# A change to a kernel

A Trainium2 kernel in raw Bass. Each change is traced through the code before it is run; then its result is given, and at the end why.

## The inputs

From the reference program:

~~~python
D_MODEL = 1024
BATCH = 1
SEQ = 4096
DEPTH = 1
DEC_BATCH = 8
DEC_SEQ = 4
PAST_LEN = 4096
PAGE_SIZE = 128
D_ATTN = D_MODEL // 2
D_RNN = D_MODEL // 2
D_MIX = D_ATTN + D_RNN
HEAD_DIM = 64
N_HEADS = D_ATTN // HEAD_DIM
N_KV_HEADS = 2
N_IDX_HEADS = 8
IDX_HEAD_DIM = 32
TOPK_MAX = 256
Q_BLOCK = 128
ROPE_THETA = 10000.0
CONV_WIDTH = 4
RG_BLOCKS = 8
RG_BLOCK_W = D_RNN // RG_BLOCKS
RG_C = 8.0
N_GROUPS = 4
EXPERTS_PER_GROUP = 8
N_EXPERTS = N_GROUPS * EXPERTS_PER_GROUP
TOP_K_IN_GROUP = 2
D_EXPERT = 256
MOE_BLOCK = 128
NORM_EPS = 1e-6
D_Q = N_HEADS * HEAD_DIM
D_KV = N_KV_HEADS * HEAD_DIM
D_IQ = N_IDX_HEADS * IDX_HEAD_DIM
SPLITS = (D_Q, D_KV, D_KV, D_IQ, IDX_HEAD_DIM, N_IDX_HEADS, D_RNN, D_RNN)
D_IN = D_Q + 2 * D_KV + D_IQ + IDX_HEAD_DIM + N_IDX_HEADS + 2 * D_RNN
kernel_name = 'hymba_dsa_rglru_hmoe_step'
~~~

The reference program's inputs, by name, type and shape:

~~~text
x_prompt: float32 [1, 4096, 1024]
x_sample: float32 [8, 4, 1024]
cache_k: float32 [1, 320, 128, 2, 64]
cache_v: float32 [1, 320, 128, 2, 64]
cache_idx_k: float32 [1, 320, 128, 32]
state_conv: float32 [1, 8, 3, 512]
state_rglru: float32 [1, 8, 512]
page_table: int32 [8, 32]
c_prompt: float32 [1, 1024]
c_sample: float32 [8, 1024]
ada_w: float32 [1, 1024, 6144]
ada_b: float32 [1, 6144]
norm1_g: float32 [1, 1024]
w_in: float32 [1, 1024, 2088]
conv_w: float32 [1, 4, 512]
conv_b: float32 [1, 512]
rg_wa: float32 [1, 8, 64, 64]
rg_ba: float32 [1, 512]
rg_wx: float32 [1, 8, 64, 64]
rg_bx: float32 [1, 512]
rg_lambda: float32 [1, 512]
attn_out_g: float32 [1, 512]
rnn_out_g: float32 [1, 512]
w_out: float32 [1, 1024, 1024]
norm2_g: float32 [1, 1024]
router_grp_w: float32 [1, 1024, 4]
router_grp_b: float32 [1, 4]
router_exp_w: float32 [1, 1024, 32]
router_exp_b: float32 [1, 32]
exp_w_gate: float32 [1, 32, 1024, 256]
exp_w_up: float32 [1, 32, 1024, 256]
exp_w_down: float32 [1, 32, 256, 1024]
final_g: float32 [1024]
~~~

## The kernel

This version passes the check below. Parts that the changes do not touch are left out, as marked.

~~~python
import math
from contextlib import ExitStack, contextmanager
import numpy as np
import concourse.bass as bass
from concourse import mybir
F32 = mybir.dt.float32
BF16 = mybir.dt.bfloat16
I32 = mybir.dt.int32
U32 = mybir.dt.uint32
ALU = mybir.AluOpType
ACT = mybir.ActivationFunctionType
AX = mybir.AxisListType
ds = bass.ds
P = 128
D = 1024
DC = D // P
SEQ = 4096
PT = SEQ // P
T = PT + 1
NS, DECQ = 8, 4
SR = NS * DECQ
NTOK = T * P
NH, NKV, HD = 8, 2, 64
G = NH // NKV
IH, ID = 8, 32
RN = 512
RC = RN // P
# ... lines 28 to 30 left out
TOPK = 256
PAGE = 128
PAST = 4096
NEG = -3.0e38
DROP = -1.0e30
CUT = 512
# ... lines 37 to 40 left out
def wait(e, sem, v):
    if not (isinstance(v, int) and v <= 0):
        e.wait_ge(sem, v)
@contextmanager
def phase_semaphore(nc, name):
    sem = nc.alloc_semaphore(name)
    yield sem
    nc.clear_and_free_semaphores([sem])
@contextmanager
def phase_end(nc):
    yield
    nc.all_engine_barrier()
class Chain:
    def __init__(self, e, sem):
        self.e, self.sem, self.n = e, sem, 0
    def link(self, ins):
# ... lines 57 to 62 stand in the diff
def rms_scale(v, ch, out, ssq, width, k):
    at = 1 if width == D else 2
    ch.link(v.tensor_tensor(out, ssq, k[:, at:at + 1], ALU.mult))
    ch.link(v.tensor_tensor(out, out, k[:, 3:4], ALU.add))
    return v.tensor_tensor(out, out, k[:, 0:1], ALU.pow)
def phase_ada(nc, A, S):
    with ExitStack() as ctx:
        ctx.enter_context(phase_end(nc))
        sb = lambda n, s, d=F32: ctx.enter_context(nc.sbuf_tensor(n, s, d))
        pb = lambda n, s: ctx.enter_context(nc.psum_tensor(n, s, F32))
        R = 1 + NS
        c = sb("ada_c", [R, D]); sg = sb("ada_sg", [R, D]); sc = sb("ada_sc", [R, D])
        cT = sb("ada_cT", [P, DC, R])
        w = sb("ada_w_sb", [P, 2, DC, CUT])
        mod = sb("ada_mod", [R, 6 * D]); bias = sb("ada_bias", [R, 6 * D])
        gain = sb("ada_gain", [R, 2, D])
        zero = sb("ada_zero", [P, D])
        pT = pb("ada_pT", [P, DC, 16]); pm = pb("ada_pm", [P, 2, CUT])
        s = {n: ctx.enter_context(phase_semaphore(nc, "ada_" + n)) for n in
             ("c_loaded", "sig", "silu", "transposed", "cT", "product", "summed", "gains", "zeroed", "stored", "own")}
# ... lines 83 to 85 left out
        with nc.Block() as block:
            @block.sync
            def _(e):
                e.dma_start(c[0:1, :], A["c_prompt"]).then_inc(s["c_loaded"], 16)
                e.dma_start(c[1:R, :], A["c_sample"]).then_inc(s["c_loaded"], 16)
                for n in range(NW):
                    wait(e, s["product"], n - 1)
                    e.dma_start(w[:, n % 2], wv[:, :, n * CUT:(n + 1) * CUT]).then_inc(w_loaded[n % 2], 16)
                e.wait_ge(s["gains"], 2)
                e.dma_start(S["mod"], mod[:, :]).then_inc(s["stored"], 16)
                e.wait_ge(s["zeroed"], 1)
                e.dma_start(S["xs"][SR:P, :], zero[SR:P, :]).then_inc(s["stored"], 16)
                e.dma_start(S["attn"][PT * P + SR:NTOK, :], zero[0:P - SR, 0:RN]).then_inc(s["stored"], 16)
                e.dma_start(S["xs"][0:SR, :], A["x_sample"].rearrange("n t d -> (n t) d")).then_inc(s["stored"], 16)
                for k in range(RC):
                    e.dma_start(S["rnnT"][k, :, SEQ + SR:NTOK], zero[:, 0:P - SR]).then_inc(s["stored"], 16)
                e.wait_ge(s["stored"], 16 * (4 + RC))
# ... lines 103 to 106 left out
            def _(e):
                e.dma_start(bias[:, :], A["ada_b"].partition_broadcast(R) if False else A["ada_b"][0:1, :].to_broadcast([R, 6 * D])).then_inc(s["c_loaded"], 16)
                e.dma_start(gain[:, 0, :], A["norm1_g"][0:1, :].to_broadcast([R, D])).then_inc(s["c_loaded"], 16)
# ... lines 110 to 113 left out
            def _(e):
# ... lines 115 to 120 left out
                for n in range(NW):
                    e.wait_ge(s["product"], n + 1)
                    at = slice(n * CUT, (n + 1) * CUT)
# ... lines 124 to 141 left out
def load_mods(e, S, sem, pr, sa, which):
    n = 0
    for k, m in enumerate(which):
        at = slice(m * D, (m + 1) * D)
# ... lines 146 to 152 left out
def phase_project(nc, A, S):
    with ExitStack() as ctx:
        ctx.enter_context(phase_end(nc))
        sb = lambda n, s, d=F32: ctx.enter_context(nc.sbuf_tensor(n, s, d))
        pb = lambda n, s: ctx.enter_context(nc.psum_tensor(n, s, F32))
# ... lines 158 to 200 left out
        with nc.Block() as block:
            @block.sync
            def _(e):
# ... lines 204 to 206 left out
                def body(st, par):
# ... lines 208 to 219 left out
                    if valid(t):
# ... lines 221 to 232 left out
                        if isinstance(t, int):
                            dst = [S["xrT"][:, :, t * P:(t + 1) * P], S["ygT"][:, :, t * P:(t + 1) * P]]
                        else:
                            dst = [S[k].rearrange("c p (t n) -> c p t n", n=P)[:, :, ds(t, 1), :].rearrange("c p o n -> c p (o n)") for k in ("xrT", "ygT")]
# ... lines 237 to 239 left out
                        dst = S["iq_parts"][tile:tile + 3 * ID, :] if isinstance(t, int) else S["iq_parts"][ds(tile, 3 * ID), :]
                        dst = dst.rearrange("(k r) (a j n) -> j r k a n", k=3, a=2, j=4)
# ... lines 242 to 249 left out
            def stored(e, t, q):
# ... lines 251 to 281 left out
                            e.sem_inc(s["tick"], 1)
# ... lines 283 to 289 left out
            def _(e):
                def body(st, par):
# ... lines 292 to 322 left out
                    if valid(t):
# ... lines 324 to 328 left out
                        else:
                            at = ds(t * P, P) if not isinstance(t, int) else slice(t * P, (t + 1) * P)
# ... lines 331 to 340 left out
            def _(e):
# ... lines 342 to 352 left out
                def body(st, par):
                    t = st
                    if valid(t):
# ... lines 356 to 363 left out
                        for kv in range(NKV):
                            src = zz[:, kv * 256:(kv + 1) * 256].rearrange("p (h a d) -> p h a d", h=G, a=2)
                            dst = qr[:, par, :, kv, :].rearrange("p g (a d) -> p g a d", a=2)
# ... lines 367 to 428 left out
def phase_setup(nc, A, S):
    own = nc.alloc_semaphore("identity_steps")
    with nc.Block() as block:
        @block.gpsimd
        def _(e):
            for k, value in enumerate((-0.5, 1.0 / D, 1.0 / RN, EPS)):
                e.memset(S["norm_k"][:, k:k + 1], value)
            e.memset(S["ident"][:, :], 0.0).then_inc(own, 1)
            e.wait_ge(own, 1)
            e.affine_select(out=S["ident"][:, :], in_=S["ident"][:, :], compare_op=ALU.not_equal, fill=1.0, base=0,
                            pattern=[[-1, P]], channel_multiplier=1).then_inc(own, 1)
            e.wait_ge(own, 2)
def phase_attend(nc, A, S):
    with ExitStack() as ctx:
        ctx.enter_context(phase_end(nc))
        sb = lambda n, s, d=F32: ctx.enter_context(nc.sbuf_tensor(n, s, d))
        pb = lambda n, s: ctx.enter_context(nc.psum_tensor(n, s, F32))
        Q = sb("at_q", [P, NH, P])
        IQH = sb("at_iq_stack", [P, 2, 2, IH, P], BF16)
        QUERY_PARTS = ((0, 0, 1, 1), (0, 2, 1, 2)); KEY_PARTS = ((0, 1, 0, 1), (2, 0, 2, 1))
        r = sb("at_relu", [P, 2, CUT])
        sc = sb("at_score", [P, SEQ])
        cum = sb("at_cum", [P, SEQ])
        high = cum[:, :].bitcast(BF16)[:, 0:SEQ]; byte1 = cum[:, :].bitcast(BF16)[:, SEQ:2 * SEQ]
        byte0 = sb("at_byte0", [P, SEQ], BF16)
        eq = sb("at_eq", [P, SEQ], BF16); drop = sb("at_drop", [P, SEQ], BF16)
        causal = sb("at_causal", [P, 4, CUT])
# ... lines 456 to 472 stand in the diff
        def steps(e, body, restart=None):
            def at(t):
                return (t, t // 4, t % 4) if 0 <= t < PT else None
            body(at(0), None, None, None, 0)
            for g in range(GROUPS):
                for k in (range(4 * g, 4 * g + 4) if g == 0 else (4 * g,)):
                    body(at(k + 1), at(k), at(k - 1), k - 2 if k >= 2 else None, (k + 1) % 2)
                if g == 0:
# ... lines 481 to 488 left out
                body(at(k + 1), at(k), at(k - 1), k - 2, (k + 1) % 2)
            body(None, None, at(PT - 1), PT - 2, 1)
# ... lines 491 to 496 left out
        with nc.Block() as block:
            @block.sync
            def _(e):
                e.dma_start(causal[:, :, :], A["causal_tab"].rearrange("p (a n) -> p a n", a=4)).then_inc(s["setup"], 16)
                e.wait_ge(s["zeroed"], 1)
                def stack(to, source, table, sem):
                    for a, parts in enumerate(table):
                        for b, part in enumerate(parts):
                            e.dma_start(to(slice(32 * b, 32 * b + 32), a), source(slice(32 * b, 32 * b + 32), part)).then_inc(sem, 16)
# ... lines 506 to 517 stand in the diff
                        if not isinstance(t, int) or t >= 2:
                            wait(e, s["dot"], 8 * chunks(g, i) - 8 * (g + 1 if not isinstance(i, int) or i else g))
                        wait(e, s["iq"], STACKED * t)
                        first = t * 3 * ID if isinstance(t, int) else t * (3 * ID)
                        src = S["iq_parts"][first:first + 3 * ID, :] if isinstance(t, int) else S["iq_parts"][ds(first, 3 * ID), :]
                        half = IQH[:, par, :, :, :] if isinstance(par, int) else IQH[:, ds(par, 1), :, :, :].rearrange("p o a h n -> p (o a) h n")
                        stack(lambda rows, a: half[rows, a, :, :].rearrange("p h n -> p (h n)"),
                              lambda rows, part: src[ID * part:ID * part + ID, :], QUERY_PARTS, s["iq"])
                    if done is not None:
                        store(done)
                    if counted:
                        src = spilled(counted[0], 0, 4)
                        for kv in range(NKV):
                            if attended:
                                _, g, i = attended
                                wait(e, s["qk"], 8 * chunks(g, i) + (kv + 1) * G * (g + 1))
                            rows = slice(HD * kv, HD * kv + HD)
                            e.dma_start(Q[rows, kv * G:(kv + 1) * G, :], src[rows]).then_inc(s["q%d" % kv], 16)
                steps(e, body)
                store(PT - 1)
                e.wait_ge(s["stored"], 16 * PT)
            @block.gpsimd
            def _(e):
                e.memset(Q[:, :, :], 0.0).then_inc(s["zeroed"], 1)
# ... lines 542 to 586 stand in the diff
                ident = S["ident"][:, :]
                e.wait_ge(s["keys_stacked"], STACKED)
                def body(scored, counted, attended, done, par):
                    nkI = scored[1] + 1 if scored else 0
                    nkA = attended[1] + 1 if attended else 0
                    baseI = 8 * chunks(*scored[1:]) if scored else 0
                    baseA = 8 * chunks(*attended[1:]) if attended else 0
                    def half(a, h):
# ... lines 595 to 597 left out
                    def dot(h, c):
                        n = h * nkI + c
                        if n == 0:
                            e.wait_ge(s["iq"], STACKED * (scored[0] + 1))
                        wait(e, s["relu"], baseI + n - 1)
                        for a in range(2):
                            last = e.matmul(pD[:, n % 2, :], half(a, h), keys[:, a, c * CUT:(c + 1) * CUT], start=a == 0, stop=a == 1)
                        last.then_inc(s["dot"], 1)
                    def logits(tile, h, c):
# ... lines 607 to 609 left out
                        wait(e, s["ttr"], 8 * chunks(*tile[1:]) + m - 1)
                        e.matmul(pS[:, m % 2, :], Q[:, h, :], KT[:, c * CUT:(c + 1) * CUT], start=True, stop=True).then_inc(s["qk"], 1)
                    def flip_round(h, c):
                        m = h * nkA + c
                        e.wait_ge(s["exp"], baseA + m + 1)
                        wait(e, s["evac"], baseA + m - 1)
                        for j in range(4):
                            last = e.transpose(pT[:, m % 2, j * P:(j + 1) * P], sm[:, h % 2, c * CUT + j * P:c * CUT + (j + 1) * P], ident)
                        last.then_inc(s["tr"], 1)
                    def values(m):
# ... lines 620 to 641 stand in the diff
            @block.vector
            def _(e):
                ch = Chain(e, s["own"])
                e.wait_ge(s["setup"], 16)
                rest = sm[:, 0, :]
                ch.link(e.tensor_copy(eq[:, :], IKT[:, :]))
                ch.link(e.tensor_tensor(rest, IKT[:, :], eq[:, :], ALU.subtract))
                ch.link(e.tensor_copy(drop[:, :], rest))
                ch.link(e.tensor_tensor(byte0[:, :], rest, drop[:, :], ALU.subtract))
                e.sem_inc(s["keys_split"], 1)
                e.wait_ge(s["keys_stacked"], STACKED)
                def masked(i):
                    return causal[:, i, :] if isinstance(i, int) else causal[:, ds(i, 1), :].rearrange("p o n -> p (o n)")
                def body(scored, counted, attended, done, par):
                    nkI = scored[1] + 1 if scored else 0
                    nkA = attended[1] + 1 if attended else 0
                    baseI = 8 * chunks(*scored[1:]) if scored else 0
                    baseA = 8 * chunks(*attended[1:]) if attended else 0
                    def add(h, c):
                        n = h * nkI + c
                        at = sc[:, c * CUT:(c + 1) * CUT]
                        t = scored[0]
                        w = IW[:, t, h:h + 1] if isinstance(t, int) else IW[:, ds(t, 1), h:h + 1].rearrange("p o h -> p (o h)")
# ... lines 665 to 671 stand in the diff
                            e.wait_ge(s["acc"], baseI + n - nkI + 1)
                            e.scalar_tensor_tensor(at, r[:, n % 2, :], w, at, ALU.mult, ALU.add).then_inc(s["acc"], 1)
                    def mask_scores():
                        e.wait_ge(s["acc"], baseI + 8 * nkI)
                        at = sc[:, (nkI - 1) * CUT:nkI * CUT]
                        ch.link(e.tensor_tensor(at, at, masked(scored[2]), ALU.add))
                        e.sem_inc(s["scored"], 1)
                    def read_logits(tile, h, c):
                        nk = tile[1] + 1
                        base, m = 8 * chunks(*tile[1:]), h * nk + c
                        if c == 0 and h > 0:
                            wait(e, s["tr"], base + (h - 1) * nk)
                        elif c == 0 and attended:
                            wait(e, s["tr"], base - nkA)
# ... lines 686 to 792 stand in the diff
    with ExitStack() as ctx:
        ctx.enter_context(phase_end(nc))
        ctx.enter_context(nc.allow_non_contiguous_dma(reason="a few vectors laid along the partitions"))
        sb = lambda n, s, d=F32: ctx.enter_context(nc.sbuf_tensor(n, s, d))
        pb = lambda n, s: ctx.enter_context(nc.psum_tensor(n, s, F32))
        x = sb("rc_x", [P, 2, 3 + SEQ]); yg = sb("rc_yg", [P, 2, SEQ]); xw = sb("rc_xw", [P, 2, NS, 3 + DECQ])
        xs = sb("rc_xs", [P, 2, SR]); ys = sb("rc_ys", [P, 2, SR])
        wa = sb("rc_wa", [P, RC, P]); wx = sb("rc_wx", [P, RC, P])
# ... lines 801 to 808 left out
        names = "zeroed params chunk0 chunk1 conv gates r_done i_done a_done u_done ratio root inner tanh mult y_done stored act_own own pool_own consts softplus e1".split()
        s = {n: ctx.enter_context(phase_semaphore(nc, "rc_" + n)) for n in names}
        segs = [(c, k) for c in range(RC) for k in range(3)]
        L = lambda k: SEG if k < 2 else SR
# ... lines 813 to 816 left out
        with nc.Block() as block:
            @block.sync
            def _(e):
# ... lines 820 to 831 left out
                def load(c):
                    q, sem = c % 2, s[f"chunk{c % 2}"]
                    e.dma_start(x[:, q, 3:], S["xrT"][c, :, 0:SEQ]).then_inc(sem, 16)
                    e.dma_start(yg[:, q, :], S["ygT"][c, :, 0:SEQ]).then_inc(sem, 16)
                    e.dma_start(ys[:, q, :], S["ygT"][c, :, SEQ:SEQ + SR]).then_inc(sem, 16)
                    e.dma_start(xs[:, q, :], S["xrT"][c, :, SEQ:SEQ + SR]).then_inc(sem, 16)
                    for j in range(3):
                        e.dma_start(xw[:, q, :, j], A["state_conv"][0, :, j, c * P:(c + 1) * P].rearrange("q p -> p q")).then_inc(sem, 16)
                load(0)
                load(1)
                for c in range(RC):
                    q = c % 2
                    at = slice(c * P, (c + 1) * P)
                    for k in range(3):
                        e.wait_ge(s["y_done"], 3 * c + k + 1)
                        dst = slice(k * SEG, k * SEG + L(k))
# ... lines 848 to 912 left out
            def _(e):
# ... lines 914 to 951 left out
                for n, (c, k) in enumerate(segs):
# ... lines 953 to 973 left out
                    else:
                        at = lambda ap, j: ap[:, 0:l].rearrange("p (q t) -> p q t", t=DECQ)[:, :, j]
# ... lines 976 to 981 left out
def phase_mix(nc, A, S):
    with ExitStack() as ctx:
        ctx.enter_context(phase_end(nc))
        ctx.enter_context(nc.allow_non_contiguous_dma(reason="a few vectors laid along the partitions"))
        sb = lambda n, s, d=F32: ctx.enter_context(nc.sbuf_tensor(n, s, d))
        pb = lambda n, s: ctx.enter_context(nc.psum_tensor(n, s, F32))
# ... lines 988 to 998 left out
        pT = pb("mx_pT", [P, RC, P]); pss = pb("mx_pss", [P, 1]); pab = pb("mx_pab", [P, 2, CUT]); pTh = pb("mx_pTh", [P, DC, P])
# ... lines 1000 to 1291 left out
def phase_sample(nc, A, S):
    SL = PAST // P
    QP_ = PAGE // SL
    NK = PAST + DECQ
    NR = NH * DECQ
    with ExitStack() as ctx:
        ctx.enter_context(phase_end(nc))
        ctx.enter_context(nc.allow_non_contiguous_dma(reason="a few vectors laid along the partitions"))
        sb = lambda n, s, d=F32: ctx.enter_context(nc.sbuf_tensor(n, s, d))
        pb = lambda n, s: ctx.enter_context(nc.psum_tensor(n, s, F32))
# ... lines 1302 to 1309 left out
        row = sb("sa_row", [SR, NK]); junk = sb("sa_junk", [SR, NK], BF16); eq = sb("sa_eq", [SR, NK], BF16); cum = sb("sa_cum", [SR, NK]); drop = sb("sa_drop", [SR, NK])
        cand = sb("sa_cand", [SR, 1], I32); flip = sb("sa_flip", [SR, 1], I32); cnt = sb("sa_cnt", [SR, 1]); need = sb("sa_need", [SR, 1]); m1 = sb("sa_m1", [SR, 1])
# ... lines 1312 to 1324 left out
        with nc.Block() as block:
            @block.sync
            def _(e):
# ... lines 1328 to 1345 left out
                for q in range(NS):
                    e.wait_ge(s["o"], q + 1)
                    for kv in range(NKV):
                        dst = S["attn"][PT * P + DECQ * q:PT * P + DECQ * (q + 1), kv * 256:(kv + 1) * 256].rearrange("t (g d) -> g t d", g=G)
# ... lines 1350 to 1371 left out
            def _(e):
# ... lines 1373 to 1376 left out
                for c in range(8):
                    e.wait_ge(s["rows_T"], c + 1)
                    dst = row[:, 0:PAST].rearrange("r (p l) -> r l p", l=SL)[:, 4 * c:4 * c + 4, :]
# ... lines 1380 to 1453 left out
            def _(e):
# ... lines 1455 to 1479 left out
                def count(op, value):
                    ch.link(e.tensor_scalar(junk[:, :], row[:, :], value, None, op, ALU.add, accum_out=cnt[:, :]))
# ... lines 1482 to 1526 left out
                    e.tensor_reduce(dp[:, :], lgt[:, :, :].rearrange("p l r -> p r l"), AX.X, ALU.add).then_inc(s["dsum"], 1)
# ... lines 1528 to 1555 left out
        sb = lambda n, s, d=F32: ctx.enter_context(nc.sbuf_tensor(n, s, d))
# ... lines 1557 to 1608 left out
def phase_experts(nc, A, S):
    with ExitStack() as ctx:
        ctx.enter_context(phase_end(nc))
        sb = lambda n, s, d=F32: ctx.enter_context(nc.sbuf_tensor(n, s, d))
        pb = lambda n, s: ctx.enter_context(nc.psum_tensor(n, s, F32))
        FC = FE // P
# ... lines 1615 to 1617 left out
        pT = pb("ex_pT", [P, DC, P]); pg = pb("ex_pg", [P, CUT]); pu = pb("ex_pu", [P, CUT]); pH = pb("ex_pH", [P, FC, P]); pY = pb("ex_pY", [P, 2, CUT])
# ... lines 1619 to 1654 left out
                        e.sem_inc(s["tick"], 1)
# ... lines 1656 to 1667 left out
                            e.sem_inc(s["tick"], 1)
# ... lines 1669 to 1671 left out
                        e.sem_inc(s["tick"], 1)
# ... lines 1673 to 1768 left out
        sb = lambda n, s, d=F32: ctx.enter_context(nc.sbuf_tensor(n, s, d))
# ... lines 1770 to 1839 left out
                            e.sem_inc(s["tick"], 1)
# ... lines 1841 to 1899 left out
    for name, shape, dtype in (
            ("ident", [P, P], F32), ("norm_k", [P, 4], F32),
            ("IW", [P, T, IH], F32),
            ("newT", [P, 2, SR], F32),
            ("BASE", [P, NE], F32),
            ("META", [P, T, 6], F32),
            ("IOTA", [P, NE], F32), ("IOTAI", [P, NE], I32), ("DEC8", [P, EG], F32), ("DECI", [P, EG], I32),
            ("DEST", [P, 2, T], I32), ("TOK", [P, NB], I32), ("WIDX", [P, NB], I32)):
        S[name] = nc.alloc_sbuf_tensor("keep_" + name, shape, dtype)
# ... lines 1909 to 1911 left out
        for name, shape in (("KT", [P, SEQ]), ("IKT", [P, SEQ]), ("V", [P, PT, P])):
# ... lines 1913 to 1933 left out
    arrays, A, S = {}, {}, {}
# ... lines 1935 to 1938 left out
    for name, shape, _ in _OUT:
        S[name] = nc.dram_tensor(f"out_{name}", shape, F32, kind="ExternalOutput").ap()
    for name, shape, dtype in _SCRATCH:
        S[name] = nc.dram_tensor(f"scratch_{name}", shape, dtype, kind="Internal").ap()
# ... lines 1943 to 1945 left out
~~~

## The check

Each version is built for the chip and then run in the instruction-level simulator with its race detector on. The run must end, and the outputs must be finite and agree with the reference within bounds. A version can fail by a data race, a semaphore race, a deadlock, NaN or inf, wrong values, a read of memory that it has not written, or a refusal by the build. The simulator fills memory that was never written with NaN and refuses most reads of bytes that still belong to an earlier tile.

## Change 1, to the kernel above

~~~diff
--- before.py
+++ after.py
@@ -57,6 +57,12 @@
         self.n += 1
         ins.then_inc(self.sem, 1)
         self.e.wait_ge(self.sem, self.n)
+    def then(self, ins):
+        self.n += 1
+        ins.then_inc(self.sem, 1)
+    def ready(self):
+        if self.n:
+            self.e.wait_ge(self.sem, self.n)
     def restart(self):
         self.e.sem_clear(self.sem)
         self.n = 0
@@ -456,17 +462,25 @@
         sm = sb("at_sm", [P, 2, SEQ]); PTs = sb("at_pt_sb", [P, 2, CUT])
         cand = sb("at_cand", [P, 1], I32); flip = sb("at_flip", [P, 1], I32); flipf = sb("at_flipf", [P, 1]); cnt = sb("at_cnt", [P, 1])
         need = sb("at_need", [P, 1]); sgn = sb("at_sgn", [P, 1]); low = sb("at_low", [P, 1]); tau = sb("at_tau", [P, 1]); found1 = sb("at_found", [P, 1])
-        mx = sb("at_mx", [P, SEQ // CUT]); m1 = sb("at_m1", [P, 1]); negm = sb("at_negm", [P, NH])
-        den = sb("at_den", [P, NH, SEQ // CUT]); dsum = sb("at_dsum", [P, 1]); rden = sb("at_rden", [P, NH])
-        out = sb("at_out", [P, RN])
+        mx = sb("at_mx", [P, SEQ // CUT]); negm = sb("at_negm", [P, NH])
+        den = sb("at_den", [P, NH, SEQ // CUT]); dsum = sb("at_dsum", [P, NH]); rden = sb("at_rden", [P, NH])
+        raw = sb("at_raw", [P, NH, HD]); out = sb("at_out", [P, NH, HD])
         pD = pb("at_pD", [P, 2, CUT]); pS = pb("at_pS", [P, 2, CUT]); pT = pb("at_pT", [P, 2, CUT]); pO = pb("at_pO", [P, 2, CUT])
         KT, IKT, V, IW = S["KT"], S["IKT"], S["V"], S["IW"]
         keys = IKT[:, :].bitcast(BF16).rearrange("p (a n) -> p a n", a=2)
         key_parts = (eq, drop, byte0)
-        names = "setup zeroed keys_split keys_stacked iq q0 q1 dot relu acc scored split_high split_low own qk ttr rowmax exp tr evac pvc out_ready kept stored tick".split()
+        names = "setup zeroed keys_split keys_stacked iq q0 q1 dot relu acc scored split_high split_low own qk ttr rowmax exp tr evac pvc raw out_ready kept stored tick".split()
         s = {n: ctx.enter_context(phase_semaphore(nc, "at_" + n)) for n in names}
         GROUPS = PT // 4
         STACKED = 16 * 8
+        FIRST = 5
+        PLAN = [[("high", b) for b in range(25, 19, -1)],
+                [("high", b) for b in range(19, 15, -1)] + [("next", 1)],
+                [("mid", b) for b in range(7, 1, -1)],
+                [("mid", b) for b in (1, 0)] + [("next", 0), ("low", 7)],
+                [("low", b) for b in range(6, 0, -1)],
+                [("low", 0), ("ties", 0)],
+                [], []]
         UNIT = 1.0 / 1024
         def chunks(g, i):
             return i * (g + 1) + 2 * g * (g + 1)
@@ -506,12 +520,12 @@
                 e.wait_ge(s["keys_split"], 1)
                 stack(lambda rows, a: keys[rows, a, :], lambda rows, part: key_parts[part][rows, :], KEY_PARTS, s["keys_stacked"])
                 def store(t):
-                    e.wait_ge(s["out_ready"], 8 * t + 8)
+                    e.wait_ge(s["out_ready"], t + 1)
                     if isinstance(t, int):
                         dst = S["attn"][t * P:(t + 1) * P, :]
                     else:
                         dst = S["attn"].rearrange("(t p) m -> p t m", p=P)[:, ds(t, 1), :].rearrange("p o m -> p (o m)")
-                    e.dma_start(dst, out[:, :]).then_inc(s["stored"], 16)
+                    e.dma_start(dst, out[:, :, :].rearrange("p h d -> p (h d)")).then_inc(s["stored"], 16)
                 def body(scored, counted, attended, done, par):
                     if scored:
                         t, g, i = scored
@@ -542,45 +556,42 @@
             @block.scalar
             def _(e):
                 def body(scored, counted, attended, done, par):
-                    def exp(tile, h, c):
-                        t, g, i = tile
+                    def relu(h, c):
+                        t, g, i = scored
+                        base, n = 8 * chunks(g, i), h * (g + 1) + c
+                        e.wait_ge(s["dot"], base + n + 1)
+                        wait(e, s["acc"], base + n - 1)
+                        e.activation(r[:, n % 2, :], pD[:, n % 2, :], ACT.Relu).then_inc(s["relu"], 1)
+                    def exp(h, c):
                         if c == 0:
-                            e.wait_ge(s["rowmax"], 8 * t + h + 1)
+                            e.wait_ge(s["rowmax"], 8 * attended[0] + h + 1)
                         row = sm[:, h % 2, c * CUT:(c + 1) * CUT]
-                        e.activation(row, row, ACT.Exp, bias=negm[:, h:h + 1], scale=HD ** -0.5,
+                        e.activation(row, row, ACT.Exp, bias=negm[:, h:h + 1], scale=-1.0,
                                      accum_out=den[:, h, c:c + 1]).then_inc(s["exp"], 1)
+                    def turned(h, c):
+                        t, g, i = attended
+                        base, m = 8 * chunks(g, i), h * (g + 1) + c
+                        e.wait_ge(s["tr"], base + m + 1)
+                        wait(e, s["pvc"], base + m - 1)
+                        e.activation(PTs[:, m % 2, :], pT[:, m % 2, :], ACT.Copy).then_inc(s["evac"], 1)
                     for h in range(NH):
-                        if scored:
-                            t, g, i = scored
-                            base, nk = 8 * chunks(g, i), g + 1
-                            for c in range(nk):
-                                n = h * nk + c
-                                e.wait_ge(s["dot"], base + n + 1)
-                                wait(e, s["acc"], base + n - 1)
-                                e.activation(r[:, n % 2, :], pD[:, n % 2, :], ACT.Relu).then_inc(s["relu"], 1)
-                        nxt = attended if h + 1 < NH else counted
-                        split = scored if h + 1 == NH else None
-                        if split:
-                            t = split[0]
-                            N = (split[1] + 1) * CUT
-                            halves = sc[:, 0:N].bitcast(BF16).rearrange("p (n k) -> p n k", k=2)
-                            bytes_ = sc[:, 0:N].bitcast(mybir.dt.uint8).rearrange("p (n k) -> p n k", k=4)
-                            e.wait_ge(s["scored"], t + 1)
-                            wait(e, s["kept"], t)
-                            e.activation(high[:, 0:N], halves[:, :, 1], ACT.Copy).then_inc(s["split_high"], 1)
-                        for c in range(max(x[1] + 1 if x else 0 for x in (nxt, attended, split))):
-                            if nxt and c <= nxt[1]:
-                                exp(nxt, (h + 1) % NH, c)
+                        for c in range(max(x[1] + 1 if x else 0 for x in (scored, attended))):
                             if attended and c <= attended[1]:
-                                t, g, i = attended
-                                base, m = 8 * chunks(g, i), h * (g + 1) + c
-                                e.wait_ge(s["tr"], base + m + 1)
-                                wait(e, s["pvc"], base + m - 1)
-                                e.activation(PTs[:, m % 2, :], pT[:, m % 2, :], ACT.Copy).then_inc(s["evac"], 1)
-                            if split and c <= split[1]:
-                                at = slice(c * CUT, (c + 1) * CUT)
-                                e.activation(byte1[:, at], bytes_[:, at, 1], ACT.Copy).then_inc(s["split_low"], 1)
-                                e.activation(byte0[:, at], bytes_[:, at, 0], ACT.Copy).then_inc(s["split_low"], 1)
+                                exp(h, c)
+                            if scored and c <= scored[1]:
+                                relu(h, c)
+                            if attended and c <= attended[1]:
+                                turned(h, c)
+                    if scored:
+                        t = scored[0]
+                        N = (scored[1] + 1) * CUT
+                        halves = sc[:, 0:N].bitcast(BF16).rearrange("p (n k) -> p n k", k=2)
+                        bytes_ = sc[:, 0:N].bitcast(mybir.dt.uint8).rearrange("p (n k) -> p n k", k=4)
+                        e.wait_ge(s["scored"], t + 1)
+                        wait(e, s["kept"], t)
+                        e.activation(high[:, 0:N], halves[:, :, 1], ACT.Copy).then_inc(s["split_high"], 1)
+                        e.activation(byte1[:, 0:N], bytes_[:, :, 1], ACT.Copy).then_inc(s["split_low"], 1)
+                        e.activation(byte0[:, 0:N], bytes_[:, :, 0], ACT.Copy).then_inc(s["split_low"], 1)
                 steps(e, body)
             @block.tensor
             def _(e):
@@ -620,22 +631,22 @@
                         h, c = divmod(m, nkA)
                         e.wait_ge(s["evac"], baseA + m + 1)
                         if c == 0:
-                            wait(e, s["out_ready"], 8 * attended[0] + h - 1)
+                            wait(e, s["raw"], 8 * attended[0] + h - 1)
                         for j in range(4):
                             k = 4 * c + j
                             last = e.matmul(pO[:, h % 2, 0:P], PTs[:, m % 2, j * P:(j + 1) * P], V[:, k, :], start=k == 0, stop=k == 4 * nkA - 1)
                         last.then_inc(s["pvc"], 1)
                     for h in range(NH):
                         nxt = attended if h + 1 < NH else counted
-                        for c in range(max(nkI, nxt[1] + 1 if nxt else 0)):
+                        for c in range(max(nkI, nkA, nxt[1] + 1 if nxt else 0)):
                             if c < nkI:
                                 dot(h, c)
                             if nxt and c <= nxt[1]:
                                 logits(nxt, (h + 1) % NH, c)
-                        for c in range(nkA):
-                            flip_round(h, c)
-                            if h * nkA + c > 0:
-                                values(h * nkA + c - 1)
+                            if c < nkA:
+                                flip_round(h, c)
+                                if h * nkA + c > 0:
+                                    values(h * nkA + c - 1)
                     if attended:
                         values(8 * nkA - 1)
                 steps(e, body)
@@ -665,7 +676,7 @@
                         e.wait_ge(s["relu"], baseI + n + 1)
                         if h == 0:
                             if c == 0 and counted:
-                                e.wait_ge(s["split_low"], 2 * chunks(*counted[1:]) + 2 * (counted[1] + 1))
+                                e.wait_ge(s["split_low"], 2 * counted[0] + 2)
                                 e.sem_inc(s["tick"], 1)
                             e.tensor_scalar(at, r[:, n % 2, :], w, None, ALU.mult).then_inc(s["acc"], 1)
                         else:
@@ -686,107 +697,131 @@
                         e.wait_ge(s["qk"], base + m + 1)
                         e.sem_inc(s["tick"], 1)
                         at = slice(c * CUT, (c + 1) * CUT)
-                        e.tensor_tensor_reduce(sm[:, h % 2, at], pS[:, m % 2, :], drop[:, at], 1.0, NEG, ALU.add, ALU.max,
+                        e.tensor_tensor_reduce(sm[:, h % 2, at], pS[:, m % 2, :], drop[:, at], -HD ** -0.5, -NEG, ALU.add, ALU.min,
                                                mx[:, c:c + 1]).then_inc(s["ttr"], 1)
                     def row_max(tile, h):
                         nk = tile[1] + 1
                         e.wait_ge(s["ttr"], 8 * chunks(*tile[1:]) + (h + 1) * nk)
-                        ch.link(e.tensor_reduce(m1[:, :], mx[:, 0:nk], AX.X, ALU.max))
-                        e.tensor_scalar(negm[:, h:h + 1], m1[:, :], -HD ** -0.5, None, ALU.mult).then_inc(s["rowmax"], 1)
-                    def finish(h):
-                        e.wait_ge(s["exp"], baseA + (h + 1) * nkA)
-                        ch.link(e.tensor_reduce(dsum[:, :], den[:, h, 0:nkA], AX.X, ALU.add))
-                        ch.link(e.reciprocal(rden[:, h:h + 1], dsum[:, :]))
-                        if h == 0:
-                            wait(e, s["stored"], 16 * attended[0])
+                        e.tensor_reduce(negm[:, h:h + 1], mx[:, 0:nk], AX.X, ALU.min).then_inc(s["rowmax"], 1)
+                    def unload(h):
                         e.wait_ge(s["pvc"], baseA + (h + 1) * nkA)
                         kv = h // G
-                        e.tensor_scalar(out[:, h * HD:(h + 1) * HD], pO[:, h % 2, kv * HD:(kv + 1) * HD], rden[:, h:h + 1], None,
-                                        ALU.mult).then_inc(s["out_ready"], 1)
+                        e.tensor_copy(raw[:, h, :], pO[:, h % 2, kv * HD:(kv + 1) * HD]).then_inc(s["raw"], 1)
+                    def normalize():
+                        e.wait_ge(s["exp"], baseA + 8 * nkA)
+                        ch.link(e.tensor_reduce(dsum[:, :], den[:, :, 0:nkA], AX.X, ALU.add))
+                        ch.link(e.reciprocal(rden[:, :], dsum[:, :]))
+                        e.wait_ge(s["raw"], 8 * attended[0] + 8)
+                        wait(e, s["stored"], 16 * attended[0])
+                        ch.link(e.tensor_tensor(out[:, :, :], raw[:, :, :], rden[:, :].unsqueeze(2).to_broadcast([P, NH, HD]), ALU.mult))
+                        e.sem_inc(s["out_ready"], 1)
                     def count(row, op, value):
-                        ch.link(e.tensor_scalar(eq[:, 0:row.shape[1]], row, value, None, op, ALU.add, accum_out=cnt[:, :]))
+                        ch.ready()
+                        ch.then(e.tensor_scalar(eq[:, 0:row.shape[1]], row, value, None, op, ALU.add, accum_out=cnt[:, :]))
                     def sign(tile, hi):
                         e.wait_ge(s["split_high"], tile[0] + 1)
                         e.sem_inc(s["tick"], 1)
                         count(hi, ALU.is_ge, 0.0)
+                        ch.ready()
                         ch.link(e.tensor_scalar(need[:, :], cnt[:, :], TOPK - 0.5, None, ALU.is_lt))
                         ch.link(e.tensor_scalar(found1[:, :], need[:, :], -65536.0, None, ALU.mult))
                         ch.link(e.tensor_copy(cand[:, :], found1[:, :]))
                         ch.link(e.tensor_scalar(cand[:, :], cand[:, :], 1 << 30, None, ALU.bitwise_xor))
-                        ch.link(e.tensor_scalar(sgn[:, :], need[:, :], -2 * UNIT, UNIT, ALU.mult, ALU.add))
-                        ch.link(e.tensor_scalar(low[:, :], need[:, :], -255 * UNIT, 128 * UNIT, ALU.mult, ALU.add))
-                    def bits(hi, top, end):
-                        for b in range(top, end - 1, -1):
+                        ch.then(e.tensor_scalar(sgn[:, :], need[:, :], -2 * UNIT, UNIT, ALU.mult, ALU.add))
+                        ch.then(e.tensor_scalar(low[:, :], need[:, :], -255 * UNIT, 128 * UNIT, ALU.mult, ALU.add))
+                    def piece(tile, what, arg, third):
+                        N = (tile[1] + 1) * CUT
+                        hi, k1, k0, mark = high[:, 0:N], byte1[:, 0:N], byte0[:, 0:N], eq[:, 0:N]
+                        if what == "high" and third == 0:
                             count(hi, ALU.is_ge, cand[:, :].bitcast(F32))
-                            ch.link(e.tensor_scalar(flip[:, :], cnt[:, :], TOPK - 0.5, float(1 << b), ALU.is_lt, ALU.mult))
-                            nxt = (1 << (b - 1)) if b > 16 else 0
-                            ch.link(e.scalar_tensor_tensor(cand[:, :], cand[:, :], nxt, flip[:, :], ALU.bitwise_xor, ALU.bitwise_xor))
-                    def next_byte(row, above, found):
-                        mark = eq[:, 0:row.shape[1]]
-                        ch.link(e.tensor_scalar(mark, above, found, -1.0, ALU.is_ge, ALU.add))
-                        ch.link(e.scalar_tensor_tensor(mark, above, found, mark, ALU.is_gt, ALU.add))
-                        ch.link(e.scalar_tensor_tensor(row, row, sgn[:, :], mark, ALU.mult, ALU.add))
-                        ch.link(e.tensor_copy(tau[:, :], low[:, :]))
-                    def byte_bits(row, top, end):
-                        for b in range(top, end - 1, -1):
-                            count(row, ALU.is_ge, tau[:, :])
-                            ch.link(e.tensor_scalar(flipf[:, :], cnt[:, :], TOPK - 0.5, -(1 << b) * UNIT, ALU.is_lt, ALU.mult))
-                            nxt = (1 << (b - 1)) * UNIT if b else 0.0
-                            ch.link(e.scalar_tensor_tensor(tau[:, :], flipf[:, :], nxt, tau[:, :], ALU.add, ALU.add))
-                    def search(tile, part):
+                        elif what == "high" and third == 1:
+                            ch.ready()
+                            ch.then(e.tensor_scalar(flip[:, :], cnt[:, :], TOPK - 0.5, float(1 << arg), ALU.is_lt, ALU.mult))
+                        elif what == "high":
+                            ch.ready()
+                            nxt = (1 << (arg - 1)) if arg > 16 else 0
+                            ch.then(e.scalar_tensor_tensor(cand[:, :], cand[:, :], nxt, flip[:, :], ALU.bitwise_xor, ALU.bitwise_xor))
+                        elif what == "next":
+                            row, above, found = (k1, hi, cand[:, :].bitcast(F32)) if arg == 1 else (k0, k1, found1[:, :])
+                            if third == 0:
+                                if arg == 1:
+                                    e.wait_ge(s["split_low"], 2 * tile[0] + 2)
+                                    e.sem_inc(s["tick"], 1)
+                                else:
+                                    ch.ready()
+                                    ch.then(e.tensor_copy(found1[:, :], tau[:, :]))
+                                ch.ready()
+                                ch.then(e.tensor_scalar(mark, above, found, -1.0, ALU.is_ge, ALU.add))
+                            elif third == 1:
+                                ch.ready()
+                                ch.then(e.scalar_tensor_tensor(mark, above, found, mark, ALU.is_gt, ALU.add))
+                            else:
+                                ch.ready()
+                                ch.then(e.scalar_tensor_tensor(row, row, sgn[:, :], mark, ALU.mult, ALU.add))
+                                ch.then(e.tensor_copy(tau[:, :], low[:, :]))
+                        elif what in ("mid", "low"):
+                            if third == 0:
+                                count(k1 if what == "mid" else k0, ALU.is_ge, tau[:, :])
+                            elif third == 1:
+                                ch.ready()
+                                ch.then(e.tensor_scalar(flipf[:, :], cnt[:, :], TOPK - 0.5, -(1 << arg) * UNIT, ALU.is_lt, ALU.mult))
+                            else:
+                                ch.ready()
+                                nxt = (1 << (arg - 1)) * UNIT if arg else 0.0
+                                ch.then(e.scalar_tensor_tensor(tau[:, :], flipf[:, :], nxt, tau[:, :], ALU.add, ALU.add))
+                        elif what == "ties":
+                            if third == 0:
+                                count(k0, ALU.is_gt, tau[:, :])
+                            elif third == 1:
+                                ch.ready()
+                                ch.then(e.tensor_scalar(need[:, :], cnt[:, :], -1.0, float(TOPK), ALU.mult, ALU.add))
+                                ch.then(e.tensor_scalar(mark, k0, tau[:, :], None, ALU.is_equal))
+                            else:
+                                ch.ready()
+                                ch.then(e.tensor_tensor_scan(cum[:, 0:N], mark, mark, 0.0, ALU.add, ALU.bypass))
+                    def mask_keys(tile):
                         N = (tile[1] + 1) * CUT
-                        hi, k1, k0, mark, kept = high[:, 0:N], byte1[:, 0:N], byte0[:, 0:N], eq[:, 0:N], drop[:, 0:N]
-                        if part == 0:
-                            sign(tile, hi)
-                            bits(hi, 30, 26)
-                        elif part == 1:
-                            bits(hi, 25, 20)
-                        elif part == 2:
-                            bits(hi, 19, 16)
-                            e.wait_ge(s["split_low"], 2 * chunks(*tile[1:]) + 2 * (tile[1] + 1))
-                            e.sem_inc(s["tick"], 1)
-                            next_byte(k1, hi, cand[:, :].bitcast(F32))
-                        elif part == 3:
-                            byte_bits(k1, 7, 2)
-                        elif part == 4:
-                            byte_bits(k1, 1, 0)
-                            ch.link(e.tensor_copy(found1[:, :], tau[:, :]))
-                            next_byte(k0, k1, found1[:, :])
-                        elif part == 5:
-                            byte_bits(k0, 7, 2)
-                        elif part == 6:
-                            byte_bits(k0, 1, 0)
-                            count(k0, ALU.is_gt, tau[:, :])
-                            ch.link(e.tensor_scalar(need[:, :], cnt[:, :], -1.0, float(TOPK), ALU.mult, ALU.add))
-                            ch.link(e.tensor_scalar(mark, k0, tau[:, :], None, ALU.is_equal))
-                            ch.link(e.tensor_tensor_scan(cum[:, 0:N], mark, mark, 0.0, ALU.add, ALU.bypass))
-                        else:
-                            ch.link(e.scalar_tensor_tensor(mark, cum[:, 0:N], need[:, :], mark, ALU.is_gt, ALU.mult))
-                            ch.link(e.tensor_scalar(kept, k0, tau[:, :], DROP, ALU.is_lt, ALU.mult))
-                            ch.link(e.scalar_tensor_tensor(kept, mark, DROP, kept, ALU.mult, ALU.add))
-                            ch.link(e.tensor_tensor(drop[:, N - CUT:N], drop[:, N - CUT:N], masked(tile[2]), ALU.add))
-                            e.sem_inc(s["kept"], 1)
+                        k0, mark, kept = byte0[:, 0:N], eq[:, 0:N], drop[:, 0:N]
+                        ch.ready()
+                        ch.then(e.scalar_tensor_tensor(mark, cum[:, 0:N], need[:, :], mark, ALU.is_gt, ALU.mult))
+                        ch.link(e.tensor_scalar(kept, k0, tau[:, :], DROP, ALU.is_lt, ALU.mult))
+                        ch.link(e.scalar_tensor_tensor(kept, mark, DROP, kept, ALU.mult, ALU.add))
+                        ch.link(e.tensor_tensor(drop[:, N - CUT:N], drop[:, N - CUT:N], masked(tile[2]), ALU.add))
+                        e.sem_inc(s["kept"], 1)
                     for h in range(NH):
                         nxt = attended if h + 1 < NH else counted
-                        for c in range(max(nkI, nxt[1] + 1 if nxt else 0)):
+                        pieces = PLAN[h] if counted else ()
+                        rounds = max(nkI, nkA, nxt[1] + 1 if nxt else 0, 1)
+                        for c in range(rounds):
+                            here = pieces[c * len(pieces) // rounds:(c + 1) * len(pieces) // rounds]
+                            if here:
+                                piece(counted, *here[0], 0)
                             if c < nkI:
                                 add(h, c)
+                            if here:
+                                piece(counted, *here[0], 1)
                             if nxt and c <= nxt[1]:
                                 read_logits(nxt, (h + 1) % NH, c)
+                            for n, one in enumerate(here):
+                                for third in (range(3) if n else (2,)):
+                                    piece(counted, *one, third)
                         if nxt:
                             row_max(nxt, (h + 1) % NH)
+                        if counted and h == NH - 2:
+                            mask_keys(counted)
+                        if attended and h > 0:
+                            unload(h - 1)
                         if scored and h == NH - 1:
                             mask_scores()
-                        if counted and h < NH - 1:
-                            search(counted, h + 1)
-                        elif scored and h == NH - 1:
-                            search(scored, 0)
-                        if attended and h > 0:
-                            finish(h - 1)
+                            sign(scored, high[:, 0:(scored[1] + 1) * CUT])
+                            for b in range(30, 30 - FIRST, -1):
+                                for third in range(3):
+                                    piece(scored, "high", b, third)
                     if attended:
-                        finish(NH - 1)
+                        unload(NH - 1)
+                        normalize()
                         e.wait_ge(s["rowmax"], 8 * attended[0] + (9 if counted else 8))
-                        e.wait_ge(s["out_ready"], 8 * attended[0] + 8)
+                    ch.ready()
                 steps(e, body, ch.restart)
 def phase_recur(nc, A, S):
     SEG = 2048
~~~

### Trace

1. Hunks in order.
 - `Chain` gains `then` (increment, no wait) and `ready` (wait for the count).
 - Allocations: `m1` goes; `dsum` becomes [P, NH]; `raw` and a 3-D `out` [P, NH, HD] appear; semaphore `raw` is added; `FIRST` and `PLAN` are added.
 - sync: `store` waits `out_ready >= t + 1`.
 - scalar: per (h, c) the order is `exp`, `relu`, `turned`; `exp` now works on the attended tile only; the splits move behind the head loop, with whole-width low bytes.
 - tensor: `values` waits on `raw`; flips and values join the main c loop.
 - vector: `split_low` counts 2 per tile; the logits reduce uses scale -1/8 and min; `row_max` writes `negm` directly; `finish` is split into `unload` and `normalize`; the search is cut into pieces; `sign` and five high bits run at the end of the body.

2. Space: `raw` adds 2 KiB per partition and `dsum` 28 bytes, while `m1` leaves. Part of the tile list is left out, so no total can be formed. No new PSUM tensor is added.

3. Sign change: `(pS + drop) * -0.125`, taking scale as applied to the result, gives -l/8. The min over it is -max/8, which is `negm`. `exp` with scale -1.0 and that bias gives exp(l/8 - max/8), the old value. DROP becomes +1.25e29 and underflows to 0 after exp. The minimum starts at 3.0e38. Consistent.

4. Does the new interleave deadlock? Take t=1 attended, nk=1.
 - ACT `exp(0,0)` waits `rowmax >= 9`, raised in the previous body at h=7.
 - PE at h=0 issues the dot, logits(1,0), then a flip that waits `exp >= 9` (baseA = 8). Vector `read_logits(attended,1,0)` waits `tr >= base + 0`, already met.
 - `turned(0,0)` waits `tr >= 9`. The PE flip at h=1 waits `exp >= 10`, which follows `rowmax >= 10`, raised by Vector at the end of its h=0 trip. `values(0)` then waits `evac >= 9`.
 No cycle appears.

5. Does `values` block on `raw`? Head h at c=0 waits `raw >= 8t + h - 1`. `unload(h-2)` runs at Vector's h-1 trip and needs the last values of head h-2, which PE issues at (h-1, 0). At h=7 the wait is 8t+6, met by `unload(5)` on trip 6. So ACT can reach its splits: `scored` is raised by `mask_scores` before Vector waits on `split_high`, and `kept >= t` was raised on trip 6. With nk=8 the same order holds. This closes.

6. Search pieces: the five high bits 30..26 are done in the scored body, then PLAN continues with 25..16, next byte, 7..0, next byte, 7..0, ties. Every bit appears once. With rounds = 1 the slice takes the whole list; with 8 rounds and 6 items the slices are disjoint and complete. The order is thirds 0, 1, 2 for the first item and then the rest. Each dependent instruction is preceded by `ready`: `sgn` and `low` use `then`, and the next `count` opens with `ready`. `mask_keys` sits on h=6, after `read_logits(attended, 7)` and a `row_max` that waits for `ttr`, so `drop` is free. Its last instruction is linked before logits of the counted tile read `drop` on h=7.

7. `high` and `byte1` alias `cum`. The scan writes `cum` on h=5 and `mask_keys` reads it on h=6 before `kept`. ACT's `wait(e, s["kept"], t)` protects the next split. `sc` reuse at h=0 waits `split_low >= 2 * counted[0] + 2`, which matches two increments per tile.

8. `raw` reuse: the next tile's `unload(0)` comes after `normalize`, whose multiply is linked on the same engine. `out` waits for `stored >= 16 * t`. Both hold.

9. `den` changed reader. Formerly `finish(h)` read `den[:, h, 0:nkA]` one head at a time; heads 0 to 5 were read before the h=7 `row_max` of the next tile. Now `e.tensor_reduce(dsum[:, :], den[:, :, 0:nkA], ...)` reads all heads at the end of the body. The writer is `accum_out=den[:, h, c:c + 1]`, and `den` is not double buffered. What holds back the next tile's `exp(0, 0)`?

10. Run bodies k=1 and k=2 in group 0, both printed directly in `steps`. Body k=1 has scored 2, counted 1, attended 0.
 - Vector at h=7: add, `read_logits(counted, 0, 0)`, then `row_max(counted, 0)`, which raises `rowmax` to 9. After it come `unload(6)`, `mask_scores`, `sign` (waits `split_high >= 3`), five bits of count, flip and xor, `unload(7)`, then `normalize`, which reads `den[:, 0:8, 0:1]`.
 - ACT: after `turned(7,0)` it waits `scored >= 3` and `kept >= 2`, and performs three Copies. Then body k=2 (attended 1) opens with `exp(0, 0)`, whose only wait is `rowmax >= 8 * 1 + 0 + 1 = 9`. It writes `den[:, 0, 0:1]`.

11. Could some other wait cover this? `scored` is raised before `sign`; `kept` for tile 1 is raised on h=6; `rowmax` 9 comes before `normalize`. Nothing ACT waits on before that exp is raised after the reduce. In the other direction, `normalize` waits `exp >= baseA + 8 * nkA = 8`, which covers tile 0's exps only. The write of `den[:, 0, 0]` by ACT and its read by Vector are therefore unordered. The Trainium skill (the architecture overview) says that engines run in parallel and are ordered only through semaphores.

12. Likely timing: Vector has at least fifteen chained instructions after `split_high`, while ACT has only two Copies left. The exp probably lands first, and tile 0's head 0 would then be divided by tile 1's sum. That wrong value is the consequence of the same unordered pair.

13. Remaining: `negm[:, 0]` is rewritten by `row_max(counted, 0)` after `tr` shows that heads 0 to 6 were flipped, so its exp is finished. `sm[:, 0]` has the same guard. `pO` alternates banks and is guarded by `raw`. The broadcast `rden.unsqueeze(2)` multiplies SBUF operands on Vector, which is legal.

14. Weighing: no deadlock and no illegal operand was found. The missing order on `den` exists at every body boundary that has a next tile, starting at the first attended tile. The forecast is a data race between ACT's `exp` for head 0 of the next tile and Vector's `normalize`, ranked above the wrong values it would also give.

Verdict before the run: it fails with a data race (chance of passing: 4 in 100).

### Result

The version failed with a data race.

~~~text
RaceCondition: Single-core race (core 0)
READ(at_den) without proper synchronization with prior op WRITE(at_den) which is Activation instruction #384, but this READ is only synchronized with Activation instructions through #381.
Prior Instruction I-4057 : ACT Activation wait:S[at_rowmax]>=9 out=[dt.float32@at_sm_set:[[8192, 128], [1, 512]], dt.float32@at_den_set:[[64, 128], [1, 1]]] in=[dt.float32@at_sm_set:[[8192, 128], [1, 512]], dt.float32@at_negm_set:[[8, 128], [1, 1]], -1, 0] func=ActivationFunctionType.Exp  update:S[at_exp]++1
Current Instruction I-29016 : DVE TensorReduce wait:S[at_exp]>=8 out=[dt.float32@at_dsum_set:[[8, 128], [1, 8]]] in=[dt.float32@at_den_set:[[64, 128], [8, 8], [1, 1]]] op=AluOpType.add axis=AxisListType.X  update:S[at_own]++1
~~~

## Trying a fix

Steps 9 to 11 found it: `normalize` reads `at_den` behind `at_exp>=8`, synchronized through Activation #381; the next `exp(0, 0)`, #384, waits only `at_rowmax>=9`. It needs `out_ready`. Likewise, `row_max` lost the link between reading and rewriting `mx`; a `rowmax` wait restores that.

~~~diff
--- before.py
+++ after.py
@@ -566,4 +566,6 @@
                         if c == 0:
                             e.wait_ge(s["rowmax"], 8 * attended[0] + h + 1)
+                            if h == 0:
+                                wait(e, s["out_ready"], attended[0])
                         row = sm[:, h % 2, c * CUT:(c + 1) * CUT]
                         e.activation(row, row, ACT.Exp, bias=negm[:, h:h + 1], scale=-1.0,
@@ -704,4 +706,5 @@
                         e.wait_ge(s["ttr"], 8 * chunks(*tile[1:]) + (h + 1) * nk)
                         e.tensor_reduce(negm[:, h:h + 1], mx[:, 0:nk], AX.X, ALU.min).then_inc(s["rowmax"], 1)
+                        e.wait_ge(s["rowmax"], 8 * tile[0] + h + 1)
                     def unload(h):
                         e.wait_ge(s["pvc"], baseA + (h + 1) * nkA)
~~~

For attended tile t, `out_ready >= t` is raised after tile t-1's linked reduce and multiply, so no new `den` write can pass the read. That normalize waits for the previous body's `exp`, values and stores, and `sign` ahead of it on Vector waits for the split that ACT issues in that same body, before this exp, so no cycle appears. The `rowmax` wait follows its own increment. No space is added. The remaining risk is a fault hidden in later bodies, above all in left-out loop lines; it weighs moderately against a pass. Chance of passing: 80 in 100.

The patched version passed the check.

The run confirms the two waits together; neither was tested alone, and the patched version was not run on a chip. The `out_ready` wait cures the `den` fault and keeps the batched reduce. It holds `exp(0, 0)` and what ACT issues behind it past the multiply too, more than the read needs, so that overlap with Vector's tail goes. Going back to a per-head reduce, as in the removed `finish(h)`, would be another cure. That `mx` needed its wait is not shown.

## Why change 1 failed

The deciding rule comes from the architecture page of the Trainium skill: engines run in parallel and only semaphores order them. A chip could thus divide tile 0's head 0 by tile 1's sum (not run).

Before the change, `finish(h)` reduced head h one trip later. Each head was read before Vector raised the `rowmax` that admitted the next tile's `exp` for that same head, so one copy of `den` was enough.

The trace in hindsight. The forecast was right. Steps 9 to 11 decided it, and the message confirms them. Step 12's likely timing fits the message, which lists the exp write as the prior operation. Step 14's "every body boundary" rests partly on left-out lines of `steps`; the boundary in step 10 is printed.

The trace did not examine `mx`. There, `row_max` no longer waits for completion before the next head rewrites the buffer on the same engine.

To carry over. When per-head reads of a single-buffered accumulator are gathered into one read at the end of a tile, check that some semaphore wait orders the next tile's first write after that read has completed.
